# Summing one gathered tile's expert rows on the tensor engine beside the one-hot weight build, with the dense-column schedule re-planned

A Trainium2 kernel in raw Bass, reviewed for correctness before it was run.

## The reference

~~~python
import math
import jax, jax.numpy as jnp
from jax import lax
import numpy as np
D_MODEL = 1024
BATCH = 1
SEQ = 512
DEPTH = 1
DEC_BATCH = 1
DEC_SEQ = 512
PAST_LEN = 128
GRID_W = 64
POOL_WINDOWS = (2, 4, 8, 16)
POOL_GROUP = 128
POOL_WIDTH = POOL_GROUP * len(POOL_WINDOWS)
N_HEADS = 8
N_KV_HEADS = 2
HEAD_DIM = 64
Q_WIDTH = N_HEADS * HEAD_DIM
KV_WIDTH = N_KV_HEADS * HEAD_DIM
ROPE_THETA = 10000.0
Q_BLOCK = 128
IN_WIDTH = POOL_WIDTH + Q_WIDTH + 2 * KV_WIDTH + 2 * D_MODEL
N_KEYS = 128
N_EXPERTS = N_KEYS * N_KEYS
PEER_HEADS = 8
PEER_QDIM = 256
PEER_HALF = PEER_QDIM // 2
PEER_TOPK = 16
TOKEN_CHUNK = 128
EPS = 1e-6
kernel_name = "hybrid_pool_gqa_peer_encoder"
def rmsnorm(x, g):
    xf = x.astype(jnp.float32)
    r = lax.rsqrt(jnp.mean(xf * xf, axis=-1, keepdims=True) + EPS)
    return (xf * r).astype(x.dtype) * g
def pool_mixer(p, pool_w, pool_scale):
    B, T, _ = p.shape
    t = jnp.arange(T)
    outs = []
    for gi, w in enumerate(POOL_WINDOWS):
        xg = p[..., gi * POOL_GROUP:(gi + 1) * POOL_GROUP].astype(jnp.float32)
        cs = jnp.concatenate([jnp.zeros((B, 1, POOL_GROUP), jnp.float32), jnp.cumsum(xg, axis=1)], axis=1)
        lo = jnp.clip(t - w // 2, 0, T)
        hi = jnp.clip(t + w - w // 2, 0, T)
        cnt = (hi - lo).astype(jnp.float32)[None, :, None]
        mean = (jnp.take(cs, hi, axis=1) - jnp.take(cs, lo, axis=1)) / cnt
        outs.append(mean - xg)
    pooled = jnp.stack(outs, axis=2).astype(p.dtype)
    mixed = jnp.einsum('btgc,gcd->btgd', pooled, pool_w).reshape(B, T, POOL_WIDTH)
    return mixed * pool_scale
def axial_rope(x, rows, cols):
    half = HEAD_DIM // 2
    quarter = half // 2
    inv_freq = ROPE_THETA ** (-jnp.arange(quarter, dtype=jnp.float32) / quarter)
    def rot(xs, pos):
        ang = pos.astype(jnp.float32)[:, None] * inv_freq
        cos = jnp.cos(ang)[:, None, :]
        sin = jnp.sin(ang)[:, None, :]
        a = xs[..., :quarter].astype(jnp.float32)
        b = xs[..., quarter:].astype(jnp.float32)
        return jnp.concatenate([a * cos - b * sin, b * cos + a * sin], axis=-1)
    out = jnp.concatenate([rot(x[..., :half], rows), rot(x[..., half:], cols)], axis=-1)
    return out.astype(x.dtype)
def gqa_attention(q, k, v):
    B, T = q.shape[0], q.shape[1]
    nb = T // Q_BLOCK
    grp = N_HEADS // N_KV_HEADS
    qb = q.reshape(B, nb, Q_BLOCK, N_KV_HEADS, grp, HEAD_DIM).transpose(1, 0, 2, 3, 4, 5)
    scale = HEAD_DIM ** -0.5
    def block(qblk):
        s = jnp.einsum('bqkgd,bskd->bkgqs', qblk, k).astype(jnp.float32) * scale
        pr = jax.nn.softmax(s, axis=-1).astype(v.dtype)
        return jnp.einsum('bkgqs,bskd->bqkgd', pr, v)
    o = lax.map(block, qb)
    return o.transpose(1, 0, 2, 3, 4, 5).reshape(B, T, Q_WIDTH)
def peer(h, w_query, sub_keys, expert_u, expert_v):
    B, T, D = h.shape
    n = B * T
    hc = h.reshape(n // TOKEN_CHUNK, TOKEN_CHUNK, D)
    def chunk(xc):
        C = xc.shape[0]
        q = (xc @ w_query).reshape(C, PEER_HEADS, 2, PEER_HALF)
        s = jnp.einsum('chpd,hpkd->chpk', q, sub_keys).astype(jnp.float32)
        sv, si = lax.top_k(s, PEER_TOPK)
        cand = (sv[:, :, 0, :, None] + sv[:, :, 1, None, :]).reshape(C, PEER_HEADS, PEER_TOPK * PEER_TOPK)
        cidx = (si[:, :, 0, :, None] * N_KEYS + si[:, :, 1, None, :]).reshape(C, PEER_HEADS, PEER_TOPK * PEER_TOPK)
        top_s, pos = lax.top_k(cand, PEER_TOPK)
        idx = jnp.take_along_axis(cidx, pos, axis=-1)
        gate = jax.nn.softmax(top_s, axis=-1).astype(xc.dtype)
        u = expert_u[idx]
        a = jnp.einsum('cd,chkd->chk', xc, u)
        hid = jax.nn.gelu(a, approximate=False) * gate
        return jnp.einsum('chk,chkd->cd', hid, expert_v[idx])
    return lax.map(chunk, hc).reshape(B, T, D)
def encoder_layer(x, g_mix, w_in, pool_w, pool_scale, q_norm, k_norm, w_pool_out, w_attn_out, w_out,
                  g_ffn, w_query, sub_keys, expert_u, expert_v):
    B, T, _ = x.shape
    ROWS = T // GRID_W
    rows = jnp.repeat(jnp.arange(ROWS), GRID_W)
    cols = jnp.tile(jnp.arange(GRID_W), ROWS)
    h = rmsnorm(x, g_mix)
    z = h @ w_in
    o1 = POOL_WIDTH
    o2 = o1 + Q_WIDTH
    o3 = o2 + KV_WIDTH
    o4 = o3 + KV_WIDTH
    o5 = o4 + D_MODEL
    p = z[..., :o1]
    q = z[..., o1:o2].reshape(B, T, N_HEADS, HEAD_DIM)
    k = z[..., o2:o3].reshape(B, T, N_KV_HEADS, HEAD_DIM)
    v = z[..., o3:o4].reshape(B, T, N_KV_HEADS, HEAD_DIM)
    gate_pool = jax.nn.sigmoid(z[..., o4:o5])
    gate_attn = jax.nn.sigmoid(z[..., o5:])
    pool_branch = pool_mixer(p, pool_w, pool_scale) @ w_pool_out
    q = axial_rope(rmsnorm(q, q_norm), rows, cols)
    k = axial_rope(rmsnorm(k, k_norm), rows, cols)
    attn_branch = gqa_attention(q, k, v) @ w_attn_out
    merged = gate_pool * pool_branch + gate_attn * attn_branch
    x = x + merged @ w_out
    x = x + peer(rmsnorm(x, g_ffn), w_query, sub_keys, expert_u, expert_v)
    return x
def trunk(x, g_mix, w_in, pool_w, pool_scale, q_norm, k_norm, w_pool_out, w_attn_out, w_out,
          g_ffn, w_query, sub_keys, expert_u, expert_v, g_final):
    for l in range(DEPTH):
        x = encoder_layer(x, g_mix[l], w_in[l], pool_w[l], pool_scale[l], q_norm[l], k_norm[l],
                          w_pool_out[l], w_attn_out[l], w_out[l], g_ffn[l], w_query[l], sub_keys[l],
                          expert_u[l], expert_v[l])
    return rmsnorm(x, g_final)
def setup_inputs(seed: int = 0) -> dict:
    key = jax.random.key(seed)
    ks = jax.random.split(key, 17)
    f32 = jnp.float32
    nrm = lambda k, shape: jax.random.normal(k, shape, f32)
    return {
        "x_prompt": nrm(ks[0], (BATCH, SEQ, D_MODEL)),
        "x_sample": nrm(ks[1], (DEC_BATCH, DEC_SEQ, D_MODEL)),
        "g_mix": 1.0 + 0.05 * nrm(ks[2], (DEPTH, D_MODEL)),
        "w_in": nrm(ks[3], (DEPTH, D_MODEL, IN_WIDTH)) * D_MODEL ** -0.5,
        "pool_w": nrm(ks[4], (DEPTH, len(POOL_WINDOWS), POOL_GROUP, POOL_GROUP)) * POOL_GROUP ** -0.5,
        "pool_scale": 1.0 + 0.1 * nrm(ks[5], (DEPTH, POOL_WIDTH)),
        "q_norm": 1.0 + 0.05 * nrm(ks[6], (DEPTH, HEAD_DIM)),
        "k_norm": 1.0 + 0.05 * nrm(ks[7], (DEPTH, HEAD_DIM)),
        "w_pool_out": nrm(ks[8], (DEPTH, POOL_WIDTH, D_MODEL)) * POOL_WIDTH ** -0.5,
        "w_attn_out": nrm(ks[9], (DEPTH, Q_WIDTH, D_MODEL)) * Q_WIDTH ** -0.5,
        "w_out": nrm(ks[10], (DEPTH, D_MODEL, D_MODEL)) * D_MODEL ** -0.5,
        "g_ffn": 1.0 + 0.05 * nrm(ks[11], (DEPTH, D_MODEL)),
        "w_query": nrm(ks[12], (DEPTH, D_MODEL, PEER_HEADS * PEER_QDIM)) * D_MODEL ** -0.5,
        "sub_keys": nrm(ks[13], (DEPTH, PEER_HEADS, 2, N_KEYS, PEER_HALF)) * PEER_HALF ** -0.5,
        "expert_u": nrm(ks[14], (DEPTH, N_EXPERTS, D_MODEL)) * D_MODEL ** -0.5,
        "expert_v": nrm(ks[15], (DEPTH, N_EXPERTS, D_MODEL)) * 0.25,
        "g_final": 1.0 + 0.05 * nrm(ks[16], (D_MODEL,)),
    }
def reference(x_prompt, x_sample, g_mix, w_in, pool_w, pool_scale, q_norm, k_norm, w_pool_out, w_attn_out,
              w_out, g_ffn, w_query, sub_keys, expert_u, expert_v, g_final):
    y_prompt = trunk(x_prompt, g_mix, w_in, pool_w, pool_scale, q_norm, k_norm, w_pool_out, w_attn_out,
                     w_out, g_ffn, w_query, sub_keys, expert_u, expert_v, g_final)
    y_sample = trunk(x_sample, g_mix, w_in, pool_w, pool_scale, q_norm, k_norm, w_pool_out, w_attn_out,
                     w_out, g_ffn, w_query, sub_keys, expert_u, expert_v, g_final)
    return (y_prompt, y_sample)
_drawn_inputs = setup_inputs
def setup_inputs(seed=0):
    import zlib
    import numpy as np
    out = dict(_drawn_inputs(seed))
    spreads = {}
    factors = {'q_norm': 8.0, 'k_norm': 8.0}
    for name, (base, spread) in spreads.items():
        noise = np.random.default_rng([zlib.crc32(name.encode()), seed]).standard_normal(out[name].shape)
        drawn = base * np.exp(spread * noise) if base else spread * noise
        out[name] = __import__('jax').numpy.asarray(drawn.astype(out[name].dtype))
    for name, factor in factors.items():
        out[name] = (out[name] * factor).astype(out[name].dtype)
    return out
~~~

## The kernel before

This version passed the check below.

Parts that the change does not touch are left out, as marked.

~~~python
from contextlib import ExitStack
import concourse.bass as bass
from concourse import mybir
ALU = mybir.AluOpType
ACT = mybir.ActivationFunctionType
AX = mybir.AxisListType
F32 = mybir.dt.float32
U32 = mybir.dt.uint32
P = 128
BATCHES = 2
T = 512
D = 1024
TT = T // P
KD = D // P
WINDOWS = (2, 4, 8, 16)
GROUPS = len(WINDOWS)
HEADS, KV_HEADS, HD = 8, 2, 64
PAIRS = HEADS // KV_HEADS
POOL_W, Q_W, KV_W = GROUPS * P, HEADS * HD, KV_HEADS * HD
QKV_W = Q_W + 2 * KV_W
QK_HEADS = HEADS + KV_HEADS
GRID_W = 64
ROPE_THETA = 10000.0
PEER_HEADS, N_KEYS, TOPK = 8, 128, 16
HALVES = 2 * PEER_HEADS
EPS = 1e-6
CHUNK = 256
LOWEST = -3.0e38
CAND_RUNS = []
CAND = 0
# ... lines 31 to 37 left out
EDGE = 8
BAND_W = 3 * P + 2 * EDGE
BANKS = 6
WSLOTS = 4
RING = 8
BODY = 2 * RING
SUB = 2 * BODY
SLOTS = PEER_HEADS * TOPK
SUBS = SLOTS // SUB
GROUP_OF = ((0, (0, 1)), (0, (2, 3)), (1, (0, 1, 2, 3)))
FIRST_GROUP, LAST_GROUP = (0, 2), (1, 2)
TILES_BEFORE = [sum(len(tiles) for _, tiles in GROUP_OF[:g]) for g in range(len(GROUP_OF) + 1)]
GATHERED = (TT, 1)
DENSE = TT - GATHERED[1]
DENSE_T = DENSE * P
PHASE_START = {(0, 0): 0, (0, 1): GATHERED[0] * SLOTS, (1, 0): 2 * GATHERED[0] * SLOTS,
               (1, 1): (2 * GATHERED[0] + GATHERED[1]) * SLOTS}
BLOCK = 32
BLOCKS = DENSE_T // BLOCK
OH_RING = 8
LONG = 2 * SUB
LONGS = SLOTS // LONG
UNIT_COLS = 4
UNITS_BESIDE = {(0, 1): 3, (1, 0): 2, (1, 1): 2}
UNITS_START = {(0, 1): 0}
UNITS_START[(1, 0)] = UNITS_START[(0, 1)] + GATHERED[0] * LONGS * UNITS_BESIDE[(0, 1)]
UNITS_START[(1, 1)] = UNITS_START[(1, 0)] + GATHERED[1] * LONGS * UNITS_BESIDE[(1, 0)]
assert UNITS_START[(1, 1)] + GATHERED[1] * LONGS * UNITS_BESIDE[(1, 1)] == N_KEYS // UNIT_COLS
PLACE_LOADS = {(0, 1): [0, 0, 0]}
PLACE_LOADS[(1, 0)] = [GATHERED[0] * LONGS] * 3
PLACE_LOADS[(1, 1)] = [GATHERED[0] * LONGS + GATHERED[1] * LONGS] * 2 + [GATHERED[0] * LONGS]
def attention_steps(g):
    return [(t, j, half) for t in GROUP_OF[g][1] for j in range(PAIRS) for half in range(KV_HEADS)]
STEPS_BEFORE = [HEADS * n for n in TILES_BEFORE]
def tile_pairs(g):
    return sorted({t // 2 for t in GROUP_OF[g][1]})
def jobs_of(g):
    b = GROUP_OF[g][0]
    if g == FIRST_GROUP[b]:
        for k in range(KD):
# ... lines 78 to 112 left out
        for tp in tile_pairs(g):
            yield (g, "out", c, tp), (g, "out", c)
    for k in range(KD):
        yield (g, "h2T", k), None
    for c in range(HALVES // 2):
        for hp in (2 * c, 2 * c + 1):
            yield (g, "query", hp), (g, "query", c)
        for hp in (2 * c, 2 * c + 1):
            yield (g, "keys", hp), (g, "query", c)
    if g == LAST_GROUP[b]:
        for t in range(GATHERED[b], TT):
            yield (g, "chosen", t), None
JOB, CHUNKS, LAST_JOB = {}, [], {}
for _g in range(len(GROUP_OF)):
    for _job, _chunk in jobs_of(_g):
        JOB[_job] = len(JOB)
        if _chunk is not None:
            if _chunk not in LAST_JOB:
                CHUNKS.append(_chunk)
# ... lines 132 to 137 left out
def encoder_kernel(nc, x_prompt, x_sample, w_in, pool_w, w_pool_out, w_attn_out, w_out, w_query,
# ... lines 139 to 142 left out
    with ctx:
        def sb(name, shape, dt=F32):
            return ctx.enter_context(nc.sbuf_tensor(name, shape, dt))
        def sem(name):
            return ctx.enter_context(nc.semaphore(name))
        def sems(name, n):
            return [sem(f"{name}{i}") for i in range(n)]
        banks = [ctx.enter_context(nc.psum_tensor(f"bank{i}", [P, 512], F32)) for i in range(BANKS)]
        o_banks = [ctx.enter_context(nc.psum_tensor(f"o_bank{i}", [P, PAIRS, P], F32)) for i in range(2)]
# ... lines 152 to 223 left out
        parts = region_s[:, 3 * DENSE_T:5 * DENSE_T].rearrange("p (t a n) -> p t a n", t=DENSE, a=2)
        part_u = region_s[:, 5 * DENSE_T:5 * DENSE_T + SLOTS].bitcast(U32)
        one_hot_i = keys_sb[:, :, :].rearrange("p a (b n) -> p (a b) n", n=P)
        one_hot_j = gate_attn[:, :, :].rearrange("p a (b n) -> p (a b) n", n=P)
        blocks = [region_q[:, 0:N_KEYS * BLOCK], region_p[:, 0:N_KEYS * BLOCK]]
        weight_dram = nc.dram_tensor("expert_weights", (P, BLOCKS, N_KEYS, BLOCK), F32, kind="Internal").ap()
        u_cols = [wslot[:, n, 0:D].rearrange("p (k i) -> p k i", k=KD) for n in range(2)]
        v_cols = [wslot[:, 2 + n, 0:D] for n in range(2)]
        UNIT = UNIT_COLS * DENSE_T
        weights_in = [region_p[:, 0:UNIT], region_p[:, UNIT:2 * UNIT], region_s[:, 0:UNIT]]
        hidden = [region_q[:, n * DENSE_T:(n + 1) * DENSE_T] for n in range(2)]
        dense_out = banks
        dense_in = [o[:, :, :].rearrange("p a b -> p (a b)")
                    for o in o_banks]
        bank_filled, bank_freed = sems("bank_filled", BANKS), sems("bank_freed", BANKS)
        o_filled, o_freed = sems("o_filled", 2), sems("o_freed", 2)
        w_loaded = sems("w_loaded", WSLOTS)
        keys_loaded = sems("keys_loaded", WSLOTS)
        x_loaded = sems("x_loaded", TT)
# ... lines 243 to 251 left out
        merged_ready, x1_ready = sem("merged_ready"), sem("x1_ready")
        std2_ready, h2_ready = sem("std2_ready"), sem("h2_ready")
        halves_done = sem("halves_done")
        top_ready, top_exp = sem("top_ready"), sem("top_exp")
        idx_ready = sem("idx_ready")
        row_landed = sems("row_landed", RING)
        rows_used = sem("rows_used")
        idx_staged, slot_ok = sem("idx_staged"), sem("slot_ok")
        dots_saved, gelu_ready = sem("dots_saved"), sem("gelu_ready")
        parts_ready, one_hot_ready = sem("parts_ready"), sem("one_hot_ready")
        block_filled, block_freed = sems("block_filled", 2), sems("block_freed", 2)
        block_moved, block_stored = sem("block_moved"), sems("block_stored", 2)
        u_loaded, v_loaded, weights_loaded = sems("u_loaded", 2), sems("v_loaded", 2), sems("weights_loaded", 3)
        col_filled, col_moved = sem("col_filled"), sem("col_moved")
        hidden_ready, col_added = sem("hidden_ready"), sem("col_added")
        dense_added = sem("dense_added")
        std3_ready, y_ready, y_stored = sem("std3_ready"), sem("y_ready"), sem("y_stored")
        def filled(eng, *job):
            n = JOB[job]
            eng.wait_ge(bank_filled[n % BANKS], n // BANKS + 1)
            return banks[n % BANKS]
        def moved(eng, *job):
            n = JOB[job]
            eng.wait_ge(bank_freed[n % BANKS], n // BANKS + 1)
        def frees(*job):
            return bank_freed[JOB[job] % BANKS]
        block = ctx.enter_context(nc.Block())
        @block.sync
        def _(sp):
# ... lines 281 to 292 left out
            load_x(0)
            sp.dma_start(ident[:], ident_c).then_inc(first_loaded, 16)
            sp.dma_start(g_mix_sb[:], g_mix).then_inc(first_loaded, 16)
            w_in_cols = {"p": 0, "q": POOL_W, "kv": POOL_W + Q_W, "gate_pool": POOL_W + QKV_W,
                         "gate_attn": POOL_W + QKV_W + D}
            for g in range(len(GROUP_OF)):
                if g == FIRST_GROUP[1]:
                    load_x(1)
                for n, chunk in enumerate(chunk_order(g)):
# ... lines 302 to 326 left out
                    if name == "query":
                        sp.dma_start(keys_sb[:, m % WSLOTS, :],
                                     keysT[:, c * 2 * N_KEYS:(c + 1) * 2 * N_KEYS]).then_inc(
                                         keys_loaded[m % WSLOTS], 16)
                    if g == 0 and n == 3:
# ... lines 332 to 349 left out
            def load_column(j, q, waits):
                if waits:
                    sp.wait_ge(col_filled, j - 1)
                sp.dma_start(u_cols[q].rearrange("p k i -> p (k i)").unsqueeze(1),
                             expert_uT[:, bass.ds(j, 1), :]).then_inc(u_loaded[q], 16)
                if waits:
                    sp.wait_ge(col_added, j + 1)
                sp.dma_start(v_cols[q].unsqueeze(1),
                             expert_v.rearrange("(i j) d -> i j d", j=N_KEYS)[:, bass.ds(j, 1), :]).then_inc(
                                 v_loaded[q], 16)
            def load_weights(j, u, waits):
                if waits is not None:
                    sp.wait_ge(hidden_ready, waits)
                sp.dma_start(weights_in[u].rearrange("p (b j t) -> p b j t", j=UNIT_COLS, t=BLOCK),
                             weight_dram[:, :, bass.ds(j, UNIT_COLS), :]).then_inc(weights_loaded[u], 16)
            def load_units(key, i, first=False):
                units = UNITS_BESIDE[key]
                for u in range(units):
# ... lines 368 to 370 left out
                    for c in range(UNIT_COLS):
                        load_column(j + c, c % 2, not (first and u == 0 and c < 2))
            for key in UNITS_BESIDE:
                begin = 0
                if key == (0, 1):
                    load_units(key, 0, True)
                    begin = 1
                else:
                    sp.wait_ge(hidden_ready, UNITS_START[key] * UNIT_COLS)
                with sp.Fori(begin, GATHERED[key[0]] * LONGS) as i:
                    load_units(key, i)
        FIRST_ALL, CONSTS_ALL = 2 * 16, 7 * 16
        def chunk_landed(eng, chunk):
            m = CHUNKS.index(chunk)
            count = 0
            for n in range(m % WSLOTS, m + 1, WSLOTS):
                count += 2 if CHUNKS[n][1] == "attn_out" else 1
            eng.wait_ge(w_loaded[m % WSLOTS], 16 * count)
            return m % WSLOTS
        @block.tensor
        def _(pe):
            def fill(*job):
                n = JOB[job]
                if n >= BANKS:
                    pe.wait_ge(bank_freed[n % BANKS], n // BANKS)
                return banks[n % BANKS]
            def done(ins, *job):
                ins.then_inc(bank_filled[JOB[job] % BANKS], 1)
            def turned(job, tiles, src):
                bank = fill(*job)
# ... lines 401 to 545 left out
                        moved(pe, g, "query", hp)
                        bank = fill(g, "keys", hp)
                        for n in range(len(tiles)):
                            ins = nc.tensor.matmul(bank[:, n * P:(n + 1) * P],
                                                   peer_q[:, hp % 2, n * P:(n + 1) * P],
                                                   keys_sb[:, m % WSLOTS, hp % 2 * N_KEYS:(hp % 2 + 1) * N_KEYS],
                                                   start=True, stop=True)
                        done(ins, g, "keys", hp)
            b, g = 1, LAST_GROUP[1]
            for t in range(GATHERED[b], TT):
                pe.wait_ge(parts_ready, t - GATHERED[b] + 1)
                bank = fill(g, "chosen", t)
                for a, src in enumerate((parts[:, t - GATHERED[b], 0, :], parts[:, t - GATHERED[b], 1, :],
                                         gate[:, b, t, :])):
                    ins = nc.tensor.transpose(bank[:, a * P:(a + 1) * P], src, ident[:])
                done(ins, g, "chosen", t)
            for n in range(2):
                pe.sem_inc(block_filled[n], 1)
            pe.sem_inc(col_added, 2)
            with pe.Fori(0, DENSE_T // OH_RING) as i:
                for r in range(OH_RING):
                    pe.wait_ge(one_hot_ready, i * OH_RING + r + 1)
                    if r % 4 == 0:
                        pe.wait_ge(block_freed[r // 4], i + 1)
                    ins = nc.tensor.matmul(dense_in[r // 4][:, r % 4 * P:(r % 4 + 1) * P], one_hot_i[:, r, :],
                                           one_hot_j[:, r, :], start=True, stop=True)
                    if r % 4 == 3:
                        ins.then_inc(block_filled[r // 4], 1)
            def take_column(j, q, turn):
                pe.wait_ge(u_loaded[q], turn * 16)
                if isinstance(j, int) and j < 2:
                    for n in range(2):
                        pe.wait_ge(block_freed[n], DENSE_T // OH_RING + 1)
                else:
                    pe.wait_ge(col_moved, j - 1)
                for k in range(KD):
                    ins = nc.tensor.matmul(dense_in[q][:, 0:DENSE_T], u_cols[q][:, k, :],
                                           h2T[:, k, T - DENSE_T:T], start=(k == 0), stop=(k == KD - 1))
                ins.then_inc(col_filled, 1)
            def add_column(j, q, turn, start=False, stop=False):
                pe.wait_ge(v_loaded[q], turn * 16)
                pe.wait_ge(hidden_ready, j + 1)
                for t in range(DENSE):
                    for n in range(2):
                        ins = nc.tensor.matmul(dense_out[2 * t + n][:], hidden[q][:, t * P:(t + 1) * P],
                                               v_cols[q][:, n * 512:(n + 1) * 512], start=start, stop=stop,
                                               skip_group_check=True)
                ins.then_inc(col_added, 1)
            take_column(0, 0, 1)
            take_column(1, 1, 1)
            for t in range(GATHERED[b], TT):
                moved(pe, g, "chosen", t)
            add_column(0, 0, 1, start=True)
            with pe.Fori(0, (N_KEYS - 2) // 2) as i:
                take_column(i * 2 + 2, 0, i + 2)
                add_column(i * 2 + 1, 1, i + 1)
                take_column(i * 2 + 3, 1, i + 2)
                add_column(i * 2 + 2, 0, i + 2)
            add_column(N_KEYS - 1, 1, N_KEYS // 2, stop=True)
        @block.scalar
        def _(act):
            n_act = [0]
            def link(ins):
                n_act[0] += 1
                ins.then_inc(act_step, 1)
                act.wait_ge(act_step, n_act[0])
            def move(dst, job, func=ACT.Identity, scale=1.0, view=None):
                bank = filled(act, *job)
                src = bank[:] if view is None else view(bank)
                nc.scalar.activation(dst, src, func, scale=scale).then_inc(frees(*job), 1)
            def norm1(b):
                if b:
# ... lines 618 to 621 left out
                nc.scalar.activation(stat[:, 0, :], stat[:, 0, :], ACT.Sqrt, bias=eps[:],
                                     scale=1.0 / D).then_inc(std_ready, 1)
            def projections(b):
                g = FIRST_GROUP[b]
# ... lines 626 to 635 left out
                for tp in range(2):
                    both = slice(2 * tp, 2 * tp + 2)
                    bank = pair(filled(act, g, "kv", tp))
                    nc.scalar.activation(qkv[:, both, Q_W:Q_W + KV_W], bank[:, :, 0:KV_W], ACT.Identity)
                    nc.scalar.activation(vs[b][:, both, :], bank[:, :, KV_W:], ACT.Identity).then_inc(
                        frees(g, "kv", tp), 1)
                for c in range(2):
# ... lines 643 to 645 left out
                nc.scalar.activation(head_stat[:], head_stat[:], ACT.Sqrt, bias=eps[:],
                                     scale=1.0 / HD).then_inc(head_std_ready, 1)
                for pg in range(GROUPS):
                    move(pooledT[:, pg, :], (g, "pooled", pg))
# ... lines 650 to 658 left out
            def attention(g):
# ... lines 660 to 673 left out
                def outputs(t):
                    act.wait_ge(o_filled[t % 2], (b * TT + t) // 2 + 1)
                    nc.scalar.activation(attnT[:, :, t * P:(t + 1) * P], o_banks[t % 2][:],
                                         ACT.Identity).then_inc(o_freed[t % 2], 1)
                exp(0)
                for i in range(n):
# ... lines 680 to 690 left out
            def norm2(g):
# ... lines 692 to 695 left out
                st = stat[:, 1, tiles[0]:tiles[-1] + 1]
                nc.scalar.activation(st, st, ACT.Sqrt, bias=eps[:], scale=1.0 / D).then_inc(std2_ready, 1)
            def queries(g):
                tiles = GROUP_OF[g][1]
# ... lines 700 to 708 left out
                             view=lambda bank: some(g)(bank).rearrange("p (t n) -> p t n", n=N_KEYS))
            def gate_exp(b):
                act.wait_ge(top_ready, TT * (b + 1))
                g = gate[:, b]
                nc.scalar.activation(g, g, ACT.Exp).then_inc(top_exp, 1)
            def gelu(b):
                act.wait_ge(dots_saved, sum(GATHERED[:b + 1]) * SLOTS // BODY)
                d = dots[:, 0:GATHERED[b] * SLOTS]
                nc.scalar.activation(d, d, ACT.Gelu).then_inc(gelu_ready, 1)
            def store_weights():
                for t in range(GATHERED[1], TT):
                    c = chosen[:, :, (t - GATHERED[1]) * P:(t - GATHERED[1] + 1) * P]
                    move(c, (LAST_GROUP[1], "chosen", t), view=lambda bank: bank[:, 0:3 * P].rearrange("p (a t) -> p a t", a=3))
                for n in range(2):
                    act.sem_inc(block_freed[n], 1)
                def pair(turn, stored):
                    for n in range(2):
                        if stored is not None:
                            act.wait_ge(block_stored[n], stored)
                        dst = blocks[n].rearrange("p (j t) -> p t j", t=BLOCK)
                        for q in range(BLOCK // 4):
                            act.wait_ge(block_filled[q % 2], turn + (n * BLOCK // 8 + q // 2 + 2))
                            nc.scalar.activation(dst[:, 4 * q:4 * q + 4, :],
                                                 dense_in[q % 2].rearrange("p (t j) -> p t j", t=4),
                                                 ACT.Identity).then_inc(block_freed[q % 2], 1)
                            act.wait_ge(block_freed[q % 2], turn + (n * BLOCK // 8 + q // 2 + 2))
                            act.sem_inc(block_moved, 1)
                pair(0, None)
                with act.Fori(1, BLOCKS // 2) as i:
                    pair(i * (2 * BLOCK // 8), i * 16)
            def hidden_columns(first, count):
                with act.Fori(0, count // 2) as i:
                    for q in range(2):
                        j = i * 2 + (first + q)
                        act.wait_ge(col_filled, j + 1)
                        act.wait_ge(col_added, j + 1)
                        nc.scalar.activation(hidden[q], dense_in[q][:, 0:DENSE_T], ACT.Gelu).then_inc(col_moved, 1)
            def finish(b, t):
                if t < GATHERED[b]:
                    act.wait_ge(rows_used, RING + PHASE_START[b, 1] + (t + 1) * SLOTS)
                else:
                    act.wait_ge(dense_added, t - GATHERED[b] + 1)
                link(nc.scalar.activation(last_junk, x1s[b][:, t, :], ACT.Square, accum_out=stat[:, 2, t:t + 1]))
                nc.scalar.activation(stat[:, 2, t:t + 1], stat[:, 2, t:t + 1], ACT.Sqrt, bias=eps[:],
                                     scale=1.0 / D).then_inc(std3_ready, 1)
                act.wait_ge(y_ready, b * TT + t + 1)
                act.dma_start(ys[b][0, t * P:(t + 1) * P, :], x1s[b][:, t, :]).then_inc(y_stored, 16)
            def group(g):
                pool_gates(g)
# ... lines 758 to 761 left out
            act.wait_ge(dve_step, 1)
            norm1(0)
            projections(0)
            group(0)
            group(1)
            norm1(1)
            projections(1)
            gate_exp(0)
            group(2)
            gate_exp(1)
            store_weights()
            gelu(0)
            for n in range(2):
                act.wait_ge(block_stored[n], 16 * BLOCKS // 2)
            START = {key: UNITS_START[key] * UNIT_COLS for key in UNITS_START}
            hidden_columns(0, START[1, 0])
            for t in range(TT):
                finish(0, t)
            hidden_columns(START[1, 0], START[1, 1] - START[1, 0])
            gelu(1)
            hidden_columns(START[1, 1], N_KEYS - START[1, 1])
# ... lines 783 to 786 left out
        def _(pool):
            for b in range(BATCHES):
                for phase, table in enumerate((expert_u, expert_v)):
                    base = PHASE_START[b, phase]
                    for t in range(GATHERED[b]):
                        pool.wait_ge(idx_ready, b * TT + t + 1)
                        with pool.Fori(0, SLOTS // BODY) as i:
                            for half in range(2):
                                n0 = i * BODY + base + t * SLOTS + half * RING
                                pool.wait_ge(rows_used, n0 + 1)
                                pool.sem_inc(slot_ok, 1)
                                nc.gpsimd.tensor_copy(
                                    idx_now[:, half, :],
                                    idx[:, b, bass.ds(i * BODY + t * SLOTS + half * RING, RING)]).then_inc(idx_staged, 1)
                                pool.wait_ge(idx_staged, (i * 2 + half + 1) + (base + t * SLOTS) // RING)
                                for r in range(RING):
                                    pool.wait_ge(rows_used, n0 + r + 1)
                                    pool.sem_inc(slot_ok, 1)
                                    nc.gpsimd.indirect_dma_start(
                                        ring[:, r, :], None, table,
                                        bass.IndirectOffsetOnAxis(ap=idx_now[:, half, r:r + 1], axis=0)).then_inc(row_landed[r], 16)
        @block.vector
        def _(dve):
# ... lines 810 to 813 left out
            def sync():
                dve.wait_ge(dve_step, n_dve[0])
            def link(ins):
                step(ins)
                sync()
            dotted = [0]
            def dot(count):
                for n in range(dotted[0], dotted[0] + count):
                    dve.wait_ge(row_landed[n % RING], 16 * (n // RING + 1))
                    row = ring[:, n % RING, :]
                    nc.vector.tensor_tensor_reduce(row, row, h2[:, n // SLOTS, :], 1.0, 0.0, ALU.mult, ALU.add,
                                                   dots_now[:, n % BODY:n % BODY + 1]).then_inc(rows_used, 1)
                    if n % BODY == BODY - 1:
                        dve.wait_ge(rows_used, RING + n + 1)
                        nc.vector.tensor_copy(dots[:, n + 1 - BODY:n + 1], dots_now[:]).then_inc(dots_saved, 1)
                        dve.wait_ge(dots_saved, n // BODY + 1)
                dotted[0] += count
# ... lines 831 to 837 left out
            def norm1(b):
                dve.wait_ge(std_ready, b + 1)
                link(nc.vector.reciprocal(stat[:, 0, :], stat[:, 0, :]))
                for t in range(TT):
                    nc.vector.tensor_scalar(xa[:, t, :], xa[:, t, :], stat[:, 0, t:t + 1], None,
                                            ALU.mult).then_inc(xr_ready, 1)
            def rotate(b):
                if b == 0:
# ... lines 846 to 881 left out
            def pool_out(g):
                cols = token_cols(g)
                for d in range(KD):
                    bank = filled(dve, g, "pool_out", d)
                    nc.vector.tensor_tensor(merged[:, d, cols], gate_pool[:, d, cols],
                                            bank[:, 0:cols.stop - cols.start],
                                            ALU.mult).then_inc(frees(g, "pool_out", d), 1)
            def row_max(g, i):
                bank = filled(dve, g, "s", i)
                if i >= 2:
                    dve.wait_ge(exp_ready, STEPS_BEFORE[g] + i - 1)
                nc.vector.tensor_reduce(neg_max[:, i % 2:i % 2 + 1], bank[:], AX.X, ALU.max,
                                        negate=True).then_inc(max_ready, 1)
            def normalise(g, i):
                dve.wait_ge(exp_ready, STEPS_BEFORE[g] + i + 1)
                total = prob_sum[:, i % 2:i % 2 + 1]
                nc.vector.reciprocal(total, total).then_inc(frees(g, "s", i), 1)
                moved(dve, g, "s", i)
                nc.vector.tensor_scalar(probs[:, i % 2, :], probs[:, i % 2, :], total,
# ... lines 901 to 908 left out
            def attn_out(g, rows=0):
                cols = token_cols(g)
                for d in range(KD):
# ... lines 912 to 915 left out
                    nc.vector.tensor_tensor(a, a, bank[:, 0:cols.stop - cols.start],
                                            ALU.mult).then_inc(frees(g, "attn_out", d), 1)
                    moved(dve, g, "attn_out", d)
                    nc.vector.tensor_tensor(merged[:, d, cols], merged[:, d, cols], a,
                                            ALU.add).then_inc(merged_ready, 1)
            def out(g, rows=0):
                b = GROUP_OF[g][0]
                dve.wait_ge(res_loaded, 16 * (g + 1))
                for c in range(D // CHUNK):
                    for tp in tile_pairs(g):
# ... lines 926 to 928 left out
                        nc.vector.tensor_tensor(x, x, bank[:].rearrange("p (t n) -> p t n", t=2),
                                                ALU.add).then_inc(frees(g, "out", c, tp), 1)
                for c in range(D // CHUNK):
                    for tp in tile_pairs(g):
                        moved(dve, g, "out", c, tp)
                dve.sem_inc(x1_ready, 1)
            def norm2(g):
# ... lines 936 to 941 left out
                for t in tiles:
                    nc.vector.scalar_tensor_tensor(out=h2_to_turn[b][:, t, :], in0=x1s[b][:, t, :],
                                                   scalar=stat[:, 1, t:t + 1], in1=g_row[:], op0=ALU.mult,
                                                   op1=ALU.mult).then_inc(h2_ready, 1)
                if b:
                    dve.wait_ge(h2_ready, TILES_BEFORE[g + 1])
# ... lines 948 to 981 left out
            def merge(b, t):
# ... lines 983 to 1026 left out
                dve.wait_ge(top_ready, b * TT + t + 1)
            def softmax(b):
                dve.wait_ge(top_exp, b + 1)
                top = gate[:, b].rearrange("p t (h k) -> p (t h) k", k=TOPK)
                link(nc.vector.tensor_reduce(gate_sum[:], top, AX.X, ALU.add))
                link(nc.vector.reciprocal(gate_sum[:], gate_sum[:]))
                link(nc.vector.tensor_tensor(top, top, gate_sum[:].unsqueeze(2).to_broadcast(
                    [P, TT * PEER_HEADS, TOPK]), ALU.mult))
            def weigh_column(j, u, c):
                dve.wait_ge(col_moved, j + 1)
                w = weights_in[u].rearrange("p (b j t) -> p b j t", j=UNIT_COLS, t=BLOCK)
                h = hidden[c % 2].rearrange("p (b t) -> p b t", t=BLOCK)
                nc.vector.tensor_tensor(h, h, w[:, :, c, :], ALU.mult).then_inc(hidden_ready, 1)
            def rows_and_columns(b, phase, t, i, size, take_row, first=0):
                start = PHASE_START[b, phase] + t * SLOTS + first
                units = UNITS_BESIDE.get((b, phase), 0)
                cols = units * UNIT_COLS
                for s in range(size):
                    r = s % RING
                    dve.wait_ge(row_landed[r], (i * (size // RING) + (start // RING + s // RING + 1)) * 16)
                    take_row(i, s, r, start)
                    if (s + 1) * cols // size > s * cols // size:
                        n = s * cols // size
                        u, c = n // UNIT_COLS, n % UNIT_COLS
                        if c == 0:
                            dve.wait_ge(weights_loaded[u], (i + (PLACE_LOADS[b, phase][u] + t * LONGS + 1)) * 16)
                        weigh_column(i * cols + (UNITS_START[b, phase] * UNIT_COLS + t * LONGS * cols + n), u, c)
            def dot_rows(b, t, first, size, count):
                dots_before = b * GATHERED[0] * SLOTS // BODY + (t * SLOTS + first) // BODY
                def take(i, s, r, start):
                    nc.vector.tensor_tensor_reduce(ring[:, r, :], ring[:, r, :], h2[:, t, :], 1.0, 0.0, ALU.mult,
                                                   ALU.add, dots_now[:, s % BODY:s % BODY + 1]).then_inc(rows_used, 1)
                    if s % BODY == BODY - 1:
                        dve.wait_ge(rows_used, i * size + (RING + start + s + 1))
                        nc.vector.tensor_copy(dots[:, bass.ds(i * size + (t * SLOTS + first + s + 1 - BODY), BODY)],
                                              dots_now[:]).then_inc(dots_saved, 1)
                        dve.wait_ge(dots_saved, i * (size // BODY) + (dots_before + s // BODY + 1))
                with dve.Fori(0, count) as i:
                    rows_and_columns(b, 0, t, i, size, take, first)
            def weigh(b):
                dve.wait_ge(gelu_ready, b + 1)
                n = GATHERED[b]
                d = dots[:, 0:n * SLOTS]
                link(nc.vector.tensor_tensor(d, d, gate[:, b, 0:n].rearrange("p t n -> p (t n)"), ALU.mult))
            def add_rows(b, t):
                def take(i, s, r, start):
                    dve.wait_ge(rows_used, i * LONG + (RING + start + s))
                    nc.vector.scalar_tensor_tensor(
                        out=x1s[b][:, t, :], in0=ring[:, r, :],
                        scalar=dots[:, bass.ds(i * LONG + (t * SLOTS + s), 1)],
                        in1=x1s[b][:, t, :], op0=ALU.mult, op1=ALU.add).then_inc(rows_used, 1)
                with dve.Fori(0, LONGS) as i:
                    rows_and_columns(b, 1, t, i, LONG, take)
            def split_ids(t):
                ids = idx[:, 1, t * SLOTS:(t + 1) * SLOTS]
                for a, (op, imm) in enumerate(((ALU.logical_shift_right, 7), (ALU.bitwise_and, N_KEYS - 1))):
                    link(nc.vector.tensor_scalar(part_u, ids, imm, None, op))
                    link(nc.vector.tensor_copy(parts[:, t - GATHERED[1], a, :], part_u))
                dve.sem_inc(parts_ready, 1)
            def one_hots(block):
                if block == 0:
                    for t in range(GATHERED[1], TT):
                        moved(dve, LAST_GROUP[1], "chosen", t)
                with dve.Fori(0, BLOCK // OH_RING) as i:
                    for r in range(OH_RING):
                        n = i * OH_RING + (block * BLOCK + r)
                        col = bass.ds(n, 1)
                        if r % 4 == 0:
                            dve.wait_ge(block_filled[r // 4], i + (block * BLOCK // OH_RING + 1))
                        nc.vector.tensor_scalar(one_hot_i[:, r, :], iota[:], chosen[:, 0, col], None, ALU.is_equal)
                        nc.vector.tensor_scalar(one_hot_j[:, r, :], iota[:], chosen[:, 1, col], chosen[:, 2, col],
                                                ALU.is_equal, ALU.mult).then_inc(one_hot_ready, 1)
            def add_dense():
                dve.wait_ge(col_added, N_KEYS + 2)
                for t in range(GATHERED[1], TT):
                    for n in range(2):
# ... lines 1103 to 1106 left out
            def finish(b, t):
# ... lines 1108 to 1110 left out
                nc.vector.scalar_tensor_tensor(out=x1s[b][:, t, :], in0=x1s[b][:, t, :], scalar=stat[:, 2, t:t + 1],
                                               in1=g_row[:], op0=ALU.mult, op1=ALU.mult).then_inc(y_ready, 1)
            step(nc.vector.memset(eps[:], EPS))
            dve.sem_inc(rows_used, RING)
# ... lines 1115 to 1145 left out
            attn_out(2, 2)
            out(2, 4)
            dot(8)
            norm2(2)
            dot(8)
            for hp in range(HALVES):
                top_halves(2, hp)
                dot(2)
            dot_to(32)
            for t in range(TT):
                merge(1, t)
            softmax(0)
            softmax(1)
            for t in range(GATHERED[1], TT):
                split_ids(t)
            for block in range(BLOCKS):
                one_hots(block)
            weigh(0)
            for t in range(TT):
                add_rows(0, t)
            for t in range(TT):
                finish(0, t)
            for t in range(GATHERED[1]):
                dot_rows(1, t, 0, LONG, LONGS)
            weigh(1)
            for t in range(GATHERED[1]):
                add_rows(1, t)
                finish(1, t)
# ... lines 1174 to 1198 left out
def kernel(**inputs):
# ... lines 1200 to 1217 left out
    for name, v in arrays.items():
        v = np.ascontiguousarray(v)
        given[f"in_{name}"] = v
        args.append(nc.dram_tensor(f"in_{name}", v.shape, mybir.dt.from_np(v.dtype), kind="ExternalInput").ap())
    for n in range(BATCHES):
        args.append(nc.dram_tensor(f"out_{n}", (1, T, D), F32, kind="ExternalOutput").ap())
# ... lines 1224 to 1227 left out
~~~

## The change

The change takes the first batch-0 tile's 128 gathered `expert_v` rows off the vector engine. The scalar engine scales the identity by each row's weight into an eight-slot `diag` ring, and the tensor engine multiplies each diagonal with its gathered row, accumulating in two PSUM banks. Eighty rows run while the vector engine merges batch 1, and forty-eight run between the one-hot turns; `add_sums` then folds the result into `x1s`. The dense columns are spread again over the fewer remaining row loops, with a fourth place for expert weights.

~~~diff
--- before.py
+++ after.py
@@ -57,16 +57,20 @@
 OH_RING = 8
 LONG = 2 * SUB
 LONGS = SLOTS // LONG
 UNIT_COLS = 4
-UNITS_BESIDE = {(0, 1): 3, (1, 0): 2, (1, 1): 2}
-UNITS_START = {(0, 1): 0}
-UNITS_START[(1, 0)] = UNITS_START[(0, 1)] + GATHERED[0] * LONGS * UNITS_BESIDE[(0, 1)]
-UNITS_START[(1, 1)] = UNITS_START[(1, 0)] + GATHERED[1] * LONGS * UNITS_BESIDE[(1, 0)]
-assert UNITS_START[(1, 1)] + GATHERED[1] * LONGS * UNITS_BESIDE[(1, 1)] == N_KEYS // UNIT_COLS
-PLACE_LOADS = {(0, 1): [0, 0, 0]}
-PLACE_LOADS[(1, 0)] = [GATHERED[0] * LONGS] * 3
-PLACE_LOADS[(1, 1)] = [GATHERED[0] * LONGS + GATHERED[1] * LONGS] * 2 + [GATHERED[0] * LONGS]
+PLACES = 4
+UNITS_BESIDE = {(0, 1): 3, (1, 0): 3, (1, 1): 4}
+SUMMED = 1
+SUMMED_BEFORE = SLOTS - DENSE_T // OH_RING
+TURNS = {(0, 1): (GATHERED[0] - SUMMED) * LONGS, (1, 0): GATHERED[1] * LONGS, (1, 1): GATHERED[1] * LONGS}
+UNITS_START, PLACE_LOADS = {}, {}
+_units, _loads = 0, [0] * PLACES
+for _key, _n in UNITS_BESIDE.items():
+    UNITS_START[_key], PLACE_LOADS[_key] = _units, list(_loads)
+    _units += TURNS[_key] * _n
+    _loads = [_loads[_u] + (TURNS[_key] if _u < _n else 0) for _u in range(PLACES)]
+assert _units == N_KEYS // UNIT_COLS
 def attention_steps(g):
     return [(t, j, half) for t in GROUP_OF[g][1] for j in range(PAIRS) for half in range(KV_HEADS)]
 STEPS_BEFORE = [HEADS * n for n in TILES_BEFORE]
 def tile_pairs(g):
@@ -118,9 +122,11 @@
         for hp in (2 * c, 2 * c + 1):
             yield (g, "query", hp), (g, "query", c)
         for hp in (2 * c, 2 * c + 1):
             yield (g, "keys", hp), (g, "query", c)
-    if g == LAST_GROUP[b]:
+    if g == LAST_GROUP[1]:
+        yield (g, "sums", 0), None
+        yield (g, "sums", 1), None
         for t in range(GATHERED[b], TT):
             yield (g, "chosen", t), None
 JOB, CHUNKS, LAST_JOB = {}, [], {}
 for _g in range(len(GROUP_OF)):
@@ -229,9 +235,11 @@
         weight_dram = nc.dram_tensor("expert_weights", (P, BLOCKS, N_KEYS, BLOCK), F32, kind="Internal").ap()
         u_cols = [wslot[:, n, 0:D].rearrange("p (k i) -> p k i", k=KD) for n in range(2)]
         v_cols = [wslot[:, 2 + n, 0:D] for n in range(2)]
         UNIT = UNIT_COLS * DENSE_T
-        weights_in = [region_p[:, 0:UNIT], region_p[:, UNIT:2 * UNIT], region_s[:, 0:UNIT]]
+        weights_in = [region_p[:, 0:UNIT], region_p[:, UNIT:2 * UNIT], region_s[:, 0:UNIT],
+                      region_s[:, UNIT:2 * UNIT]]
+        diag = region_s[:, 6 * T - RING * P:].rearrange("p (a n) -> p a n", n=P)
         hidden = [region_q[:, n * DENSE_T:(n + 1) * DENSE_T] for n in range(2)]
         dense_out = banks
         dense_in = [o[:, :, :].rearrange("p a b -> p (a b)")
                     for o in o_banks]
@@ -257,12 +265,13 @@
         row_landed = sems("row_landed", RING)
         rows_used = sem("rows_used")
         idx_staged, slot_ok = sem("idx_staged"), sem("slot_ok")
         dots_saved, gelu_ready = sem("dots_saved"), sem("gelu_ready")
+        weighed, diag_ready, sums_added = sem("weighed"), sem("diag_ready"), sem("sums_added")
         parts_ready, one_hot_ready = sem("parts_ready"), sem("one_hot_ready")
         block_filled, block_freed = sems("block_filled", 2), sems("block_freed", 2)
         block_moved, block_stored = sem("block_moved"), sems("block_stored", 2)
-        u_loaded, v_loaded, weights_loaded = sems("u_loaded", 2), sems("v_loaded", 2), sems("weights_loaded", 3)
+        u_loaded, v_loaded, weights_loaded = sems("u_loaded", 2), sems("v_loaded", 2), sems("weights_loaded", PLACES)
         col_filled, col_moved = sem("col_filled"), sem("col_moved")
         hidden_ready, col_added = sem("hidden_ready"), sem("col_added")
         dense_added = sem("dense_added")
         std3_ready, y_ready, y_stored = sem("std3_ready"), sem("y_ready"), sem("y_stored")
@@ -376,9 +385,9 @@
                     load_units(key, 0, True)
                     begin = 1
                 else:
                     sp.wait_ge(hidden_ready, UNITS_START[key] * UNIT_COLS)
-                with sp.Fori(begin, GATHERED[key[0]] * LONGS) as i:
+                with sp.Fori(begin, TURNS[key]) as i:
                     load_units(key, i)
         FIRST_ALL, CONSTS_ALL = 2 * 16, 7 * 16
         def chunk_landed(eng, chunk):
             m = CHUNKS.index(chunk)
@@ -551,8 +560,23 @@
                                                    keys_sb[:, m % WSLOTS, hp % 2 * N_KEYS:(hp % 2 + 1) * N_KEYS],
                                                    start=True, stop=True)
                         done(ins, g, "keys", hp)
             b, g = 1, LAST_GROUP[1]
+            for n in range(2):
+                fill(g, "sums", n)
+            def sum_rows(i, r, start=False):
+                pe.wait_ge(row_landed[r], (i + (PHASE_START[0, 1] // RING + 1)) * 16)
+                pe.wait_ge(diag_ready, i * RING + (r + 1))
+                for n in range(2):
+                    ins = nc.tensor.matmul(banks[JOB[g, "sums", n] % BANKS][:], diag[:, r, :],
+                                           ring[:, r, n * 512:(n + 1) * 512], start=start, stop=True,
+                                           skip_group_check=True)
+                ins.then_inc(rows_used, 1)
+            for r in range(RING):
+                sum_rows(0, r, start=(r == 0))
+            with pe.Fori(1, SUMMED_BEFORE // RING) as i:
+                for r in range(RING):
+                    sum_rows(i, r)
             for t in range(GATHERED[b], TT):
                 pe.wait_ge(parts_ready, t - GATHERED[b] + 1)
                 bank = fill(g, "chosen", t)
                 for a, src in enumerate((parts[:, t - GATHERED[b], 0, :], parts[:, t - GATHERED[b], 1, :],
@@ -561,17 +585,19 @@
                 done(ins, g, "chosen", t)
             for n in range(2):
                 pe.sem_inc(block_filled[n], 1)
             pe.sem_inc(col_added, 2)
-            with pe.Fori(0, DENSE_T // OH_RING) as i:
-                for r in range(OH_RING):
-                    pe.wait_ge(one_hot_ready, i * OH_RING + r + 1)
-                    if r % 4 == 0:
-                        pe.wait_ge(block_freed[r // 4], i + 1)
-                    ins = nc.tensor.matmul(dense_in[r // 4][:, r % 4 * P:(r % 4 + 1) * P], one_hot_i[:, r, :],
-                                           one_hot_j[:, r, :], start=True, stop=True)
-                    if r % 4 == 3:
-                        ins.then_inc(block_filled[r // 4], 1)
+            with pe.Fori(0, DENSE_T // OH_RING // RING) as i:
+                for v in range(RING):
+                    for r in range(OH_RING):
+                        pe.wait_ge(one_hot_ready, i * (RING * OH_RING) + (v * OH_RING + r + 1))
+                        if r % 4 == 0:
+                            pe.wait_ge(block_freed[r // 4], i * RING + (v + 1))
+                        ins = nc.tensor.matmul(dense_in[r // 4][:, r % 4 * P:(r % 4 + 1) * P], one_hot_i[:, r, :],
+                                               one_hot_j[:, r, :], start=True, stop=True)
+                        if r % 4 == 3:
+                            ins.then_inc(block_filled[r // 4], 1)
+                    sum_rows(i + SUMMED_BEFORE // RING, v)
             def take_column(j, q, turn):
                 pe.wait_ge(u_loaded[q], turn * 16)
                 if isinstance(j, int) and j < 2:
                     for n in range(2):
@@ -594,8 +620,10 @@
             take_column(0, 0, 1)
             take_column(1, 1, 1)
             for t in range(GATHERED[b], TT):
                 moved(pe, g, "chosen", t)
+            for n in range(2):
+                moved(pe, g, "sums", n)
             add_column(0, 0, 1, start=True)
             with pe.Fori(0, (N_KEYS - 2) // 2) as i:
                 take_column(i * 2 + 2, 0, i + 2)
                 add_column(i * 2 + 1, 1, i + 1)
@@ -714,38 +742,47 @@
             def gelu(b):
                 act.wait_ge(dots_saved, sum(GATHERED[:b + 1]) * SLOTS // BODY)
                 d = dots[:, 0:GATHERED[b] * SLOTS]
                 nc.scalar.activation(d, d, ACT.Gelu).then_inc(gelu_ready, 1)
+            def diagonal(i, r):
+                act.wait_ge(rows_used, i * RING + (PHASE_START[0, 1] + r + 1))
+                nc.scalar.activation(diag[:, r, :], ident[:], ACT.Identity,
+                                     scale=dots[:, bass.ds(i * RING + r, 1)]).then_inc(diag_ready, 1)
             def store_weights():
                 for t in range(GATHERED[1], TT):
                     c = chosen[:, :, (t - GATHERED[1]) * P:(t - GATHERED[1] + 1) * P]
                     move(c, (LAST_GROUP[1], "chosen", t), view=lambda bank: bank[:, 0:3 * P].rearrange("p (a t) -> p a t", a=3))
                 for n in range(2):
                     act.sem_inc(block_freed[n], 1)
-                def pair(turn, stored):
+                def pair(i, stored):
+                    turn = i * (2 * BLOCK // 8)
                     for n in range(2):
                         if stored is not None:
                             act.wait_ge(block_stored[n], stored)
                         dst = blocks[n].rearrange("p (j t) -> p t j", t=BLOCK)
                         for q in range(BLOCK // 4):
+                            if q % 2 == 0:
+                                diagonal(i + SUMMED_BEFORE // RING, n * BLOCK // 8 + q // 2)
                             act.wait_ge(block_filled[q % 2], turn + (n * BLOCK // 8 + q // 2 + 2))
                             nc.scalar.activation(dst[:, 4 * q:4 * q + 4, :],
                                                  dense_in[q % 2].rearrange("p (t j) -> p t j", t=4),
                                                  ACT.Identity).then_inc(block_freed[q % 2], 1)
                             act.wait_ge(block_freed[q % 2], turn + (n * BLOCK // 8 + q // 2 + 2))
                             act.sem_inc(block_moved, 1)
                 pair(0, None)
                 with act.Fori(1, BLOCKS // 2) as i:
-                    pair(i * (2 * BLOCK // 8), i * 16)
+                    pair(i, i * 16)
             def hidden_columns(first, count):
                 with act.Fori(0, count // 2) as i:
                     for q in range(2):
                         j = i * 2 + (first + q)
                         act.wait_ge(col_filled, j + 1)
                         act.wait_ge(col_added, j + 1)
                         nc.scalar.activation(hidden[q], dense_in[q][:, 0:DENSE_T], ACT.Gelu).then_inc(col_moved, 1)
             def finish(b, t):
-                if t < GATHERED[b]:
+                if b == 0 and t < SUMMED:
+                    act.wait_ge(sums_added, 1)
+                elif t < GATHERED[b]:
                     act.wait_ge(rows_used, RING + PHASE_START[b, 1] + (t + 1) * SLOTS)
                 else:
                     act.wait_ge(dense_added, t - GATHERED[b] + 1)
                 link(nc.scalar.activation(last_junk, x1s[b][:, t, :], ACT.Square, accum_out=stat[:, 2, t:t + 1]))
@@ -767,11 +804,15 @@
             norm1(1)
             projections(1)
             gate_exp(0)
             group(2)
+            gelu(0)
+            act.wait_ge(weighed, 1)
+            with act.Fori(0, SUMMED_BEFORE // RING) as i:
+                for r in range(RING):
+                    diagonal(i, r)
             gate_exp(1)
             store_weights()
-            gelu(0)
             for n in range(2):
                 act.wait_ge(block_stored[n], 16 * BLOCKS // 2)
             START = {key: UNITS_START[key] * UNIT_COLS for key in UNITS_START}
             hidden_columns(0, START[1, 0])
@@ -1038,8 +1079,9 @@
                 h = hidden[c % 2].rearrange("p (b t) -> p b t", t=BLOCK)
                 nc.vector.tensor_tensor(h, h, w[:, :, c, :], ALU.mult).then_inc(hidden_ready, 1)
             def rows_and_columns(b, phase, t, i, size, take_row, first=0):
                 start = PHASE_START[b, phase] + t * SLOTS + first
+                turn = (t - (SUMMED if (b, phase) == (0, 1) else 0)) * LONGS
                 units = UNITS_BESIDE.get((b, phase), 0)
                 cols = units * UNIT_COLS
                 for s in range(size):
                     r = s % RING
@@ -1048,10 +1090,10 @@
                     if (s + 1) * cols // size > s * cols // size:
                         n = s * cols // size
                         u, c = n // UNIT_COLS, n % UNIT_COLS
                         if c == 0:
-                            dve.wait_ge(weights_loaded[u], (i + (PLACE_LOADS[b, phase][u] + t * LONGS + 1)) * 16)
-                        weigh_column(i * cols + (UNITS_START[b, phase] * UNIT_COLS + t * LONGS * cols + n), u, c)
+                            dve.wait_ge(weights_loaded[u], (i + (PLACE_LOADS[b, phase][u] + turn + 1)) * 16)
+                        weigh_column(i * cols + (UNITS_START[b, phase] * UNIT_COLS + turn * cols + n), u, c)
             def dot_rows(b, t, first, size, count):
                 dots_before = b * GATHERED[0] * SLOTS // BODY + (t * SLOTS + first) // BODY
                 def take(i, s, r, start):
                     nc.vector.tensor_tensor_reduce(ring[:, r, :], ring[:, r, :], h2[:, t, :], 1.0, 0.0, ALU.mult,
@@ -1066,9 +1108,11 @@
             def weigh(b):
                 dve.wait_ge(gelu_ready, b + 1)
                 n = GATHERED[b]
                 d = dots[:, 0:n * SLOTS]
-                link(nc.vector.tensor_tensor(d, d, gate[:, b, 0:n].rearrange("p t n -> p (t n)"), ALU.mult))
+                nc.vector.tensor_tensor(d, d, gate[:, b, 0:n].rearrange("p t n -> p (t n)"),
+                                        ALU.mult).then_inc(weighed, 1)
+                dve.wait_ge(weighed, b + 1)
             def add_rows(b, t):
                 def take(i, s, r, start):
                     dve.wait_ge(rows_used, i * LONG + (RING + start + s))
                     nc.vector.scalar_tensor_tensor(
@@ -1076,8 +1120,17 @@
                         scalar=dots[:, bass.ds(i * LONG + (t * SLOTS + s), 1)],
                         in1=x1s[b][:, t, :], op0=ALU.mult, op1=ALU.add).then_inc(rows_used, 1)
                 with dve.Fori(0, LONGS) as i:
                     rows_and_columns(b, 1, t, i, LONG, take)
+            def add_sums():
+                dve.wait_ge(rows_used, RING + PHASE_START[0, 1] + SUMMED * SLOTS)
+                for n in range(2):
+                    x = x1s[0][:, 0, n * 512:(n + 1) * 512]
+                    nc.vector.tensor_tensor(x, x, banks[JOB[LAST_GROUP[1], "sums", n] % BANKS][:],
+                                            ALU.add).then_inc(frees(LAST_GROUP[1], "sums", n), 1)
+                for n in range(2):
+                    moved(dve, LAST_GROUP[1], "sums", n)
+                dve.sem_inc(sums_added, 1)
             def split_ids(t):
                 ids = idx[:, 1, t * SLOTS:(t + 1) * SLOTS]
                 for a, (op, imm) in enumerate(((ALU.logical_shift_right, 7), (ALU.bitwise_and, N_KEYS - 1))):
                     link(nc.vector.tensor_scalar(part_u, ids, imm, None, op))
@@ -1151,18 +1204,19 @@
             for hp in range(HALVES):
                 top_halves(2, hp)
                 dot(2)
             dot_to(32)
+            softmax(0)
+            weigh(0)
             for t in range(TT):
                 merge(1, t)
-            softmax(0)
             softmax(1)
             for t in range(GATHERED[1], TT):
                 split_ids(t)
             for block in range(BLOCKS):
                 one_hots(block)
-            weigh(0)
-            for t in range(TT):
+            add_sums()
+            for t in range(SUMMED, TT):
                 add_rows(0, t)
             for t in range(TT):
                 finish(0, t)
             for t in range(GATHERED[1]):
~~~

## The check

The check is the build for the chip, then a run in the instruction-level simulator with its race detector on. The run must end, and the outputs must be finite and agree with the reference within bounds. The ways it can end:

A. it passes
B. a data race: two accesses to the same memory (SBUF, PSUM or DRAM) that nothing orders, a PSUM bank conflict among them
C. a semaphore race: a wait that different increments can meet, or an increment or clear that is not ordered with a wait and can change what the wait sees
D. deadlock or hang: instructions wait on each other for ever, whether the build finds the cycle, the simulator stops, or the run times out
E. NaN or inf turns up in an output or on the way
F. wrong values: finite, but they differ from the reference by more than the check allows
G. a read of memory that was never written or still holds another tile's data, or an access out of bounds
H. the build refuses the kernel: no space, an operand or instruction that the hardware rules do not allow, or a check of the builder such as low-precision accumulation
I. the chip stops the program with an error

## The review, before the run

**`rows_used` with two incrementers.** DVE takes it to 8 + 512 = 520 and waits on the last value. The chain then runs `dots_saved`, `gelu_ready`, `weighed`, `diag_ready`, so PE's first increment follows all of DVE's. PE adds 128, reaching 648. `add_sums` waits `RING + PHASE_START[0, 1] + SUMMED * SLOTS` = 648 before DVE increments again. Safe.

**`diag` ring.** `diagonal(i, r)` waits for 513 + 8i + r. For i = 0 that is at most 520, already met. For i ≥ 1 it means PE has used row 8(i−1)+r, the previous tenant of the slot. PE waits `diag_ready` ≥ 8i + r + 1. Safe.

**Gather ring.** Row 512 + 8i + r needs `row_landed[r]` ≥ (i + 65)·16, as coded. The pool's refill waits until `rows_used` covers the row eight earlier. PE increments on the second of its two matmuls, which complete in order.

**Trip counts.** `SUMMED_BEFORE` is 128 − 48 = 80. PE does 8 + 9·8 = 80 rows, then 6·8 = 48. ACT does 10·8 diagonals, then 6 pairs of 8. The row indices agree.

**Cycles.**
- ACT's 80 diagonals come before `gate_exp(1)`. They need only PE and the pool, and `weigh(0)` now precedes `merge(1, t)`.
- In the paired part, diagonal k needs sum k−8, and sum k needs diagonal k. ACT writes that diagonal before draining turn k.
- PE waits `moved(pe, g, "sums", n)` only after it has issued every sum.

**Banks.**
- With the sums jobs at N and N+1 and chosen at N+2..N+4, all five banks differ modulo 6.
- `bank_filled` is never raised for sums, but no later job waits on those two banks.
- `add_sums` frees each once, matching n // 6 + 1.
- Only row 0 has `start=True`. Later rows find the written bits set and accumulate. `stop=True` on each is harmless under `skip_group_check`: the Trainium skill's PSUM page says the last-matmul flag has no observable effect.

**Column schedule.**
- 6·3 + 2·3 + 2·4 = 32 units, and the starts are 0, 18, 24.
- ACT's spans are 72, 24 and 32 columns, all even.
- `PLACE_LOADS` gives [6,6,6,0] and [8,8,8,0], matching the loads. `turn` subtracts `SUMMED` only for (0, 1).
- At a phase boundary SP waits for all earlier columns. Column 71 can be weighed without column 72 being loaded, so there is no cycle.

**Reuse of `dots` and `x1s`.** `dot_rows(1, …)` overwrites `dots[:, 0:128]` after the 648 wait, which follows every diagonal's read. ACT's `finish(0, 0)` waits `sums_added`, raised after both bank frees. Safe.

**Numerics.** The transposed diagonal equals itself, so the product is the per-token weighted row, summed in fp32. Ring rows are finite, so the off-diagonal zeros add nothing. Only the summation order changes.

**Least trust: `region_s`.**
- `diag` occupies columns 2048:3072, taking the width as 6·T. `chosen` appears to end at 1152, `parts` ends at 1920 and `part_u` at 2048, so these fit exactly.
- `diag` is written while DVE runs `merge(1, t)`, whose body and scratch are left out. Scratch in the last 1024 columns would race.
- `weights_in[3]` covers 1536:3072. SP first loads it after `hidden_ready` reaches 96, well after `diag` is finished.
- `last_junk`, also left out, matters here. `finish(1, 0)` can write it while DVE weighs column 127 from place 3, because the last `rows_used` increment precedes that `weigh_column`. Nothing shown puts either buffer in this range.

**Smaller doubt.** `scale=dots[:, bass.ds(i * RING + r, 1)]` is the first register-held scale operand visible on ACT. DVE already uses the same form as a scalar. All four new semaphores are few, and no SBUF is added.

Chances: A 67%, B 15%, C 4%, D 4%, E 1%, F 3%, G 1%, H 4%, I 1%.

Forecast: A

## The result

The version passed the check.

## Which parts matter

Each of these was run through the same check:

- the change without its part at lines 1070 to 1164 (from `link(nc.vector.tensor_tensor(d, d, gate[:, b, 0:n].rearrange("p t n ->`) of the kernel before: deadlocked ("DeadlockException: Deadlock detected! / simulate(): machine quiescent with 20 timeline(s) still parked — deadlock: /   core 0 I-11331: parked on SemWait { wait: SyncWait { sync_type: semaphore, id: 149, ant_name: Some("top_exp"), wait_mode: sem_ge_imm, wait_value: Some(2), wait_reg: None }, receive_overhead_ns: 7 }")

## Why

**Order of `weigh(0)`, `gate_exp(1)` and `softmax(1)`.** This is the one place that a run with a part left out tests.
- ACT's new order after `group(2)` is `gelu(0)`, `act.wait_ge(weighed, 1)`, 80 diagonals, then `gate_exp(1)`.
- On DVE, `softmax(0)` and `weigh(0)` now stand before `merge(1, t)` and `softmax(1)`. `softmax(0)` needs only `gate_exp(0)`, which ACT issues before `group(2)`.
- The run without the part at lines 1070 to 1164 puts back the old `weigh`, removes `add_sums` and restores the old DVE order. There `softmax(1)` comes before `weigh(0)`, and nothing increments `weighed`.
- DVE waits in `softmax(1)` for `top_exp` 2, which `gate_exp(1)` would give. ACT stands earlier in its own stream, at the wait for `weighed`. The tool text names `top_exp` with value 2, as this predicts.
- At least three things are broken in that run: the missing increment of `weighed`, the old order, and the missing `add_sums`, without which `act.wait_ge(sums_added, 1)` and `moved(pe, g, "sums", n)` are never met. By the code each of these alone would stop the kernel, but the run does not separate them.

**`rows_used` with increments from two engines.** DVE brings it to 8 + 512 = 520, and the chain `dots_saved`, `gelu_ready`, `weighed`, `diag_ready` places PE's first increment after that. PE adds 128, reaching 648, which is what `add_sums` waits for before DVE increments again. A DVE increment among PE's sums would have let `diagonal` or the pool pass before the right slot was free (not run).

**`diag` ring.** `diagonal(i, r)` waits for 513 + 8i + r, so for i ≥ 1 PE has finished with the slot's previous tenant. PE then waits `diag_ready` at 8i + r + 1. The row counts agree: 8 + 9·8 = 80, then 6·8 = 48.

**Interleaving with the one-hots.** PE runs sum k (counted from the first paired row) after filling turn k. ACT writes diagonal k before it evacuates turn k. Had ACT evacuated turn k+1 before writing diagonal k, it would wait for a turn that PE reaches only after sum k (not run).

**PSUM banks.** The sums use jobs N and N+1, the chosen transposes N+2 to N+4, which differ modulo 6. Only row 0 has `start=True`, once in each bank; the later rows accumulate. `add_column(0, 0, 1, start=True)` overwrites the banks, and `moved(pe, g, "sums", n)` holds it until `add_sums` has read them.

**Column schedule.** 6·3 + 2·3 + 2·4 = 32 units, which the new assertion checks. Without the `SUMMED` subtraction in `turn`, DVE's first (0, 1) turn would already wait for three loads of its first place, and its last would ask for eight where SP makes six in that phase (not run).

**`region_s`.** `diag` takes columns 2048:3072, directly after `part_u`. `weights_in[3]` covers 1536:3072 and first serves phase (1, 1), for which SP waits until `hidden_ready` is 96.

**What is not settled.** Merge's scratch and `last_junk` lie in lines left out. The pass shows no reported conflict with them, but not where they lie. No run removes the `diag` waits, the bank waits or the schedule numbers, so for those the reasoning rests on the code and the overall pass.

## On a chip

The pass says nothing measured about a chip run: neither speed nor fp32 matmul rounding there is shown. The Trainium skill's page "PSUM — Partial Sum Buffer" says that two engines in one bank and quadrant at once raise an error and can return wrong data. By the code, the sums banks depend on the `rows_used` wait of 648 and on `moved(pe, g, "sums", n)` to prevent that.

## The review in hindsight

The forecast was right. It rested in part on the counting of `rows_used` to 520 and 648, together with the remark that the 80 diagonals come before `gate_exp(1)` and that "`weigh(0)` now precedes `merge(1, t)`". The run with the DVE part left out agrees with this, but it also drops the increment of `weighed` and `add_sums`, so it does not test the order alone.

One real gap is small. The review named `merge(1, t)` as what `weigh(0)` now precedes and did not follow `top_exp`. The wait that would close a cycle under the old order is in `softmax(1)`, which needs `gate_exp(1)`, which ACT reaches only after `weighed`. The conclusion holds either way, since `weigh(0)` precedes both.

The 15% for a data race rested on merge's scratch and on `last_junk`, neither of which could be placed from the lines printed. The review said so, and the pass reported no race there.

## What to carry to other kernels

When work moves between engines and a new wait is put ahead of existing instructions in one engine's stream, list what those instructions signal and check that the engine producing the new semaphore does not need one of those signals first. Here the run with the producer's part left out was reported parked at `top_exp`, a semaphore that the change neither adds nor redefines.

When a second engine begins to increment a shared counter, write down the value at each handover and the chain that orders the two engines there.
